# A change to a kernel

A Trainium2 kernel in Tile. Each change is traced through the code before it is run; then its result is given, and at the end why.

## The inputs

From the reference program:

~~~python
D_MODEL = 1024
BATCH = 1
SEQ = 512
DEPTH = 2
DEC_BATCH = 1
DEC_SEQ = 256
PAST_LEN = 128
N_EVEN = (DEPTH + 1) // 2
N_ODD = DEPTH // 2
HY_WIDTH = D_MODEL // 2
HY_SHORT = 3
HY_EMB = 33
HY_BANDS = (HY_EMB - 1) // 2
HY_FILT = 64
HY_INNER = 2
HY_MAX_DECAY = math.log(1e-2) / 0.3
HY_MIN_DECAY = math.log(1e-2) / 1.5
MLA_HEADS = 8
MLA_NOPE = 64
MLA_ROPE = 32
MLA_V = 64
MLA_Q_RANK = 384
MLA_KV_RANK = 256
ROPE_THETA = 10000.0
Q_BLOCK = 128
EVEN_IN = 3 * HY_WIDTH + MLA_Q_RANK + MLA_KV_RANK + MLA_ROPE
EVEN_MIX = HY_WIDTH + MLA_HEADS * MLA_V
CF_WIDTH = D_MODEL // 2
CF_KERNEL = 31
POOL_WIDTH = D_MODEL // 2
POOL_WINDOWS = (2, 4, 8, 16)
POOL_GROUP = POOL_WIDTH // len(POOL_WINDOWS)
ODD_IN = 2 * CF_WIDTH + POOL_WIDTH
ODD_MIX = CF_WIDTH + POOL_WIDTH
D_FF = 4 * D_MODEL
DN_ALPHA = (2 * DEPTH) ** 0.25
DN_BETA = (8 * DEPTH) ** -0.25
LN_EPS = 1e-5
RMS_EPS = 1e-6
kernel_name = 'hyena_mla_conformer_pool_deepnorm_encoder'
_first_inputs = setup_inputs
~~~

The reference program's inputs, by name, type and shape:

~~~text
x_prompt: float32 [1, 512, 1024]
x_sample: float32 [1, 256, 1024]
ev_w_in: float32 [1, 1024, 2208]
hy_conv_w: float32 [1, 3, 1536]
hy_conv_b: float32 [1, 1536]
hy_filt_w1: float32 [1, 33, 64]
hy_filt_b1: float32 [1, 64]
hy_filt_w_inner: float32 [1, 2, 64, 64]
hy_filt_b_inner: float32 [1, 2, 64]
hy_filt_freq: float32 [1, 64]
hy_filt_w_out: float32 [1, 64, 1024]
hy_skip: float32 [1, 512]
mla_q_norm: float32 [1, 384]
mla_w_uq: float32 [1, 384, 768]
mla_kv_norm: float32 [1, 256]
mla_w_ukv: float32 [1, 256, 1024]
ev_w_out: float32 [1, 1024, 1024]
od_w_in: float32 [1, 1024, 1536]
od_b_in: float32 [1, 1536]
cf_dw_w: float32 [1, 31, 512]
cf_dw_b: float32 [1, 512]
cf_ln_g: float32 [1, 512]
cf_ln_b: float32 [1, 512]
pool_w: float32 [1, 4, 128, 128]
pool_scale: float32 [1, 512]
od_w_out: float32 [1, 1024, 1024]
od_b_out: float32 [1, 1024]
ln1_g: float32 [2, 1024]
ln1_b: float32 [2, 1024]
mlp_w1: float32 [2, 1024, 4096]
mlp_w2: float32 [2, 4096, 1024]
ln2_g: float32 [2, 1024]
ln2_b: float32 [2, 1024]
~~~

## The kernel

This version passes the check below. Parts that the changes do not touch are left out, as marked.

~~~python
import math
from contextlib import ExitStack
import numpy as np
import concourse.bass as bass
import concourse.tile as tile
from concourse import mybir
from concourse.masks import make_identity
F32 = mybir.dt.float32
F32R = mybir.dt.float32r
AF = mybir.ActivationFunctionType
ALU = mybir.AluOpType
AX = mybir.AxisListType
P = 128
D = 1024
KD = D // P
LP, LS = 512, 256
T = LP + LS
NT = T // P
SEQS = ((0, LP), (LP, LS))
# ... lines 20 to 23 left out
QSCALE = float(96 ** -0.5)
CK = 31
PADC = CK // 2
WINS = (2, 4, 8, 16)
TWO_PI = 2.0 * math.pi
RC1 = 6.28125
# ... lines 30 to 37 stand in the diff
    return w.reshape(k // P, P, m // P, P).transpose(2, 1, 0, 3)
def _moving_units(w):
    k, n = w.shape
# ... lines 41 to 44 left out
def _constants():
    f = np.float32
    out = {}
    feats = np.zeros((P, T), f)
    decay = np.zeros((8, P, 512), f)
    dl = np.abs(np.linspace(math.log(1e-2) / 1.5, math.log(1e-2) / 0.3, 512)).astype(f)
    bands = np.linspace(1e-4, 15, 16).astype(f)[None, :]
    n = 0
    for s, (off, L) in enumerate(SEQS):
# ... lines 54 to 67 left out
        nj = h // P
        fw, inv = [], []
# ... lines 70 to 80 left out
    tab = np.ones((3, P, T), f)
    for off, L in SEQS:
# ... lines 83 to 89 left out
    sel = np.zeros((P, P), f)
# ... lines 91 to 93 left out
    rc = np.zeros((4, T), f)
    for g, w in enumerate(WINS):
        for off, L in SEQS:
            pos = np.arange(L)
            st, en = np.clip(pos - w // 2, 0, L), np.clip(pos + w // 2, 0, L)
# ... lines 99 to 101 left out
def _layout(i):
# ... lines 103 to 109 left out
    kr = w[:, 2176:]
    kr = np.concatenate([kr, kr[:, 16:], kr[:, :16], np.zeros((D, 64), w.dtype)], 1)
# ... lines 112 to 133 left out
    pad = lambda a: np.concatenate([a, np.zeros((a.shape[0], P - a.shape[1]), a.dtype)], 1)
    cols = [
        np.concatenate([_cols(g["hy_conv_w"][0][j]) for j in range(3)], 1),
# ... lines 137 to 149 stand in the diff
    for l in range(2):
        rows += [g["ln1_g"][l], g["ln1_b"][l], g["ln2_g"][l], g["ln2_b"][l]]
    out["rows"] = np.stack(rows + [g["od_b_out"][0]])
    out["skip"] = g["hy_skip"]
    fw = np.zeros((P, 3, P), out["cols"].dtype)
    fw[:33, 0, :64] = g["hy_filt_w1"][0]
# ... lines 156 to 158 left out
    fo = np.zeros((P, 1024), out["cols"].dtype)
# ... lines 160 to 162 left out
class _Encoder:
    def __init__(self, tc, d, outs):
        self.tc, self.nc, self.d, self.outs = tc, tc.nc, d, outs
        self.n = self.nw = 0
        self.nraw = {}
    def pool(self, name, bufs=1, side=None, space=None, reuse="tile"):
        kw = {}
        if side:
# ... lines 171 to 177 stand in the diff
        self.n += 1
# ... lines 179 to 185 stand in the diff
        elif eng == "pool":
            self.nc.gpsimd.tensor_copy(dst, src)
        else:
            self.nc.vector.tensor_copy(dst, src)
    def lo(self, dst, src, hi, eng="dve"):
        e = self.nc.vector if eng == "dve" else self.nc.gpsimd
        e.tensor_tensor(out=dst, in0=src, in1=hi.bitcast(F32), op=ALU.subtract)
    def split(self, h, l, src, he="act", le="dve"):
        self.hi(h, src, he)
        self.lo(l, src, h, le)
# ... lines 196 to 200 left out
    def weights(self, src, n=1024):
        with self.tc.high_priority():
            pool = self.ring()
            raw = self.raw(pool)
            self.nc.sync.dma_start(raw[:, :n], src)
            h = self.t(pool, [P, 1024], "wh", F32R)
            l = self.t(pool, [P, 1024], "wl", F32R)
            self.split(h[:, :n], l[:, :n], raw[:, :n])
        return h, l
    def mm3(self, out, a, b, start, stop):
        mm = self.nc.tensor.matmul
        mm(out, a[0], b[0], start=start, stop=False)
# ... lines 213 to 219 stand in the diff
            xs = [q[:, k % 4, off : off + n] for q in x[k // 4]]
            self.mm3(out, (wh[:, k], wl[:, k]), xs, k == 0, k == KD - 1)
    def quads(self, pool, tag="quad"):
        return [
            tuple(self.t(pool, [P, 4, T], tag, F32R) for _ in range(2)) for _ in range(2)
# ... lines 225 to 249 stand in the diff
                with self.pool("l2") as lp:
                    x = self.out_proj("w_oo", mix, (2, 3, 0, 1), xp2, 4, lp)
                xs.close()
                self.mlp(1, x, 6, None)
            tail.close()
    def setup(self):
# ... lines 256 to 272 stand in the diff
            self.nc.sync.dma_start(v, self.d["rows"][r + j : r + j + 1, :].to_broadcast([P, D]))
        return rows
    def newton(self, out, var, tmp, eng):
        nc = self.nc
        eng.tensor_tensor(out=tmp, in0=out, in1=out, op=ALU.mult)
        nc.vector.tensor_tensor(out=tmp, in0=tmp, in1=var, op=ALU.mult)
# ... lines 279 to 287 left out
    def stats(self, t, pool):
        nc = self.nc
        st = self.t(pool, [P, 2, 6], "st", bufs=2)
# ... lines 291 to 295 left out
    def layer_norm(self, t, rows, pool, xq):
        nc = self.nc
        acc, mv = self.acc[t], self.stats(t, pool)
        nb = mv[:, 3:4]
        nc.vector.tensor_scalar(out=nb, in0=mv[:, 0:1], scalar1=mv[:, 2:3], scalar2=-1.0, op0=ALU.mult, op1=ALU.mult)
        for h, eng in enumerate((nc.gpsimd, nc.vector)):
            sl = slice(h * 512, h * 512 + 512)
# ... lines 303 to 310 left out
        for h in (1, 0):
            ps = self.bank("a")
            for j in range(4):
                k = 4 * h + j
# ... lines 315 to 326 stand in the diff
                    for j in range(2):
                        k = 2 * kp + j
                        a = [q[:, k % 4, t * P : t * P + P] for q in mix[k // 4]]
                        b = [w[:, j * 512 : j * 512 + 512] for w in ws[kp]]
                        self.mm3(ps, a, b, i + j == 0, i == len(kps) - 1 and j == 1)
                av = self.acc[t][:, c * 512 : c * 512 + 512]
                nc.vector.scalar_tensor_tensor(out=av, in0=av, scalar=ALPHA, in1=ps, op0=ALU.mult, op1=ALU.add)
                if c == 1:
                    self.layer_norm(t, rows, lp, xq)
        return xq
    def mlp(self, l, x, row, xp):
        nc = self.nc
        w1, w2 = self.d[f"w1_{l}"], self.d[f"w2_{l}"]
        with self.pool("ml") as mp:
            rows = self.ln_rows(mp, row)
            xq = None
            hid = {}
            def up(ms):
                rs, wus = {}, {}
# ... lines 346 to 353 left out
                for m in ms:
                    h = self.t(mp, [P, T], "hh", F32R, bufs=8)
                    lo = self.t(mp, [P, T], "hl", F32R, bufs=8)
                    sq = self.t(mp, [P, T], "sq", bufs=2)
# ... lines 358 to 372 left out
            for e in range(9):
# ... lines 374 to 384 left out
                else:
                    if xp:
                        xq = self.quads(xp)
                    ws = [[self.weights(w2[c, 2 * e + j]) for j in range(2)] for c in range(2)]
                    for t in range(NT):
                        for c in range(2):
                            down_unit(e, c, t, ws[c])
                        self.layer_norm(t, rows, mp, xq)
            return xq
# ... lines 394 to 414 stand in the diff
        for k in range(KD):
            st = self.buf(eb)
            self.nc.sync.dma_start(st, self.d["xT"][k, :, :LP])
            self.split(x[k // 4][0][:, k % 4, :LP], x[k // 4][1][:, k % 4, :LP], st)
        for k in range(0, KD, 2):
            st = self.buf(eb).rearrange("p (k t) -> p k t", k=2)
            self.nc.sync.dma_start(st, self.d["xT"][k : k + 2, :, LP:].rearrange("k p t -> p k t"))
            h, l = (q[:, k % 4 : k % 4 + 2, LP:] for q in x[k // 4])
            self.split(h, l, st)
# ... lines 424 to 442 stand in the diff
            nc.vector.tensor_scalar(out=n, in0=n, scalar1=RMAGIC, scalar2=None, op0=ALU.subtract)
# ... lines 444 to 455 stand in the diff
        n = nj * L // 2
        m = [self.t(pool, [P, 2, n], f"m{s}{e}{q}", F32R) for q in "hl"]
        for f in range(2):
            raw = self.tmp(sp)[:, :n]
            self.nc.sync.dma_start(raw, self.d[f"mat{s}"][:, src, f * n : f * n + n])
            self.split(m[0][:, f], m[1][:, f], raw, "act", "pool")
# ... lines 462 to 480 stand in the diff
                    dec2 = dec
                    if e == 0 and j == 0:
                        dec2 = self.tmp(sp)
                        nc.sync.dma_start(dec2, d["decay"][6 + s])
# ... lines 485 to 491 stand in the diff
                    for name, op, dst in (("s", ALU.add, hs), ("d", ALU.subtract, hd)):
# ... lines 493 to 499 stand in the diff
                    yield
            self.mats[s] = [self.matrix(gp, s, e, e, sp) for e in range(2)]
            yield
            self.G.append([])
            for kt in range(nj):
                self.G[s].append(self.freq(s, kt, hs, hd, lambda q: self.gt[s][kt][q], sp))
                yield
    def freq(self, s, kt, c_in, s_in, out, sp):
        nc = self.nc
        nj = SEQS[s][1] // 256
        r = []
        for f, src in ((0, c_in), (1, s_in)):
            pss = []
            for e in range(2):
                ps = self.bank("b")
                mh, ml = self.mats[s][e]
                for j in range(nj):
                    a = [m[:, f, j, kt * P : kt * P + P] for m in (mh, ml)]
                    self.mm3(ps, a, src[e, j], j == 0, j == nj - 1)
                pss.append(ps)
            odd = self.tmp(sp)
            nc.scalar.activation(odd, pss[1], AF.Copy)
            lo_, mi_ = out(2 * f), out(2 * f + 1)
            nc.vector.tensor_tensor(out=lo_, in0=pss[0], in1=odd, op=ALU.add)
            if f == 0:
                nc.vector.tensor_tensor(out=mi_, in0=pss[0], in1=odd, op=ALU.subtract)
            else:
# ... lines 527 to 545 stand in the diff
                nc.vector.tensor_scalar(
                    out=var[:, off : off + n], in0=ps[:, :n], scalar1=1.0 / (cnt * P), scalar2=RMS_EPS,
                    op0=ALU.mult, op1=ALU.add,
                )
            nc.scalar.activation(rs, var, AF.Ln)
            nc.scalar.activation(rs, rs, AF.Exp, scale=-0.5)
            self.newton(rs, var, self.t(sp, [P, T], "fa", bufs=2), nc.gpsimd)
            for i in range(cnt):
# ... lines 554 to 622 stand in the diff
                nc.gpsimd.tensor_tensor(out=zc, in0=zc, in1=conv[s][2], op=ALU.mult)
                z[c].append(zc)
        for _ in side:
            pass
        self.zT = []
        for s, (off, L) in enumerate(SEQS):
            zt = {}
            for e in range(2):
                for j in range(L // 256):
                    ps = self.bank("b")
                    for c in range(4):
                        src = z[c][s].rearrange("p (t e) -> p e t", e=2)[:, e, j * P : j * P + P]
                        nc.tensor.transpose(ps[:, c * P : c * P + P], src, self.ident)
                    zh, zl = (self.buf(eb, F32R) for _ in range(2))
# ... lines 637 to 662 stand in the diff
                    p1 = self.tmp(sp)
                    p2 = self.tmp(sp)
                    tt(V, p1, a, g, ALU.mult)
                    tt(G_, p2, b, q, ALU.mult)
                    tt(V, p1, p1, p2, ALU.subtract)
# ... lines 668 to 672 left out
                outs = []
                for o, a, b, op in (
                    (t1, ya, yb, ALU.add), (t2, wa, wb, ALU.subtract),
                    (gr, ya, yb, ALU.subtract), (gm, wa, wb, ALU.add),
                ):
                    tt(V, o, a, b, op)
# ... lines 679 to 692 stand in the diff
                x0 = self.x0[c][:, off : off + L].rearrange("p (t e) -> p e t", e=2)
                V.tensor_tensor(out=x0, in0=x0, in1=ps[:, :L].rearrange("p (e t) -> p e t", e=2), op=ALU.mult)
                src = self.x0[c][:, off : off + L]
# ... lines 696 to 729 stand in the diff
            if o == 0:
                w[p] = self.weights(d["w_qk"][p])
                wk = [v[:, 768:].rearrange("p (k m) -> p k m", k=2) for v in w[p]]
                for off, n in SEQS:
                    ps = self.bank("a")
                    for k in range(2):
                        self.mm3(
                            ps[:, :n], [v[:, k] for v in wk], [c[:, 3 + k, off : off + n] for c in cn], k == 0, k == 1
                        )
                    for kk, (a, b) in zip(K[p % 2], ((0, 64), (64, 128))):
                        self.split(kk[0][a:b, off : off + n], kk[1][a:b, off : off + n], ps[a:b, :n])
            wq = [v[:, :768].rearrange("p (h k m) -> p h k m", h=2, k=3) for v in w[p]]
            qf = self.t(ap, [P, T], "qf", bufs=1)
            q = [self.t(ap, [P, T], f"q{i}", F32R, bufs=2) for i in range(2)]
            for off, n in SEQS:
                ps = self.bank("a")
                for k in range(3):
                    self.mm3(
                        ps[:, :n], [v[:, o, k] for v in wq], [c[:, k, off : off + n] for c in cn], k == 0, k == 2
                    )
                nc.vector.tensor_tensor(
                    out=qf[:, off : off + n], in0=ps[:, :n], in1=tab[o][:, off : off + n], op=ALU.mult
                )
            self.split(q[0], q[1], qf, "act", "pool")
# ... lines 754 to 765 stand in the diff
                in1=mx.unsqueeze(2).to_broadcast([P, NT, P]),
                op=ALU.mult,
# ... lines 768 to 773 stand in the diff
            if hd < 7:
                nxt = prep(hd + 1)
            if o == 0:
                op = self.t(ap, [P, T], "op", bufs=1)
                rs = self.t(ap, [P, T], "rs", bufs=1)
# ... lines 779 to 801 stand in the diff
        nc.scalar.activation(rs[a : a + 64, off : off + L], po[b : b + 64, :L], AF.Copy)
        nc.scalar.activation(op[a : a + 64, off : off + L], po[a : a + 64, :L], AF.Copy)
# ... lines 804 to 809 stand in the diff
                df.append(self.pool_in(op, x, j))
            mix = self.quads(xp)
            for j in range(4):
                self.pool_out(op, df[j], j, mix[1])
            for c in range(2):
                bo = self.t(op, [P, 512], "nv", bufs=4)
                sl = slice(c * 512, c * 512 + 512)
# ... lines 817 to 822 left out
    def conformer_tile(self, op, x, j):
        nc, d = self.nc, self.d
        W = T + 3 * PADC
# ... lines 826 to 830 left out
        for off, n in SEQS:
# ... lines 832 to 836 left out
        for i, (off, n) in enumerate(SEQS):
# ... lines 838 to 862 left out
    def conformer_norm(self, op, co, mix):
        nc = self.nc
        for i, (off, L) in enumerate(SEQS):
            nq = L // P
            nt = []
            for t in range(nq):
                ps = self.bank("a")
                c0 = off + PADC * i + t * P
                for j in range(4):
                    nc.tensor.transpose(ps[:, j * P : j * P + P], co[j][:, c0 : c0 + P], self.ident)
                st = self.t(op, [P, 6], "st", bufs=2)
# ... lines 874 to 886 left out
    def pool_in(self, op, x, g):
        nc, d = self.nc, self.d
        PD = 8
        W = T + 3 * PD
# ... lines 891 to 893 left out
        wu = self.weights(d["w_oi"][8 + g])
        for i, (off, n) in enumerate(SEQS):
# ... lines 896 to 899 left out
        rc = self.t(op, [P, T], "rcn", bufs=1)
        nc.sync.dma_start(rc, d["rcount"][g : g + 1, :].to_broadcast([P, T]))
        cur, lo, hi = u, 0, W
        sh = [(1, 0), (1, 1), (2, 2), (4, 4)]
# ... lines 904 to 912 left out
        for i, (off, n) in enumerate(SEQS):
# ... lines 914 to 924 left out
        dh = self.t(op, [P, T], "dh", F32R, bufs=1)
        dl = self.t(op, [P, T], "dl", F32R, bufs=1)
        self.split(dh, dl, df)
        for off, n in SEQS:
# ... lines 929 to 945 left out
    outs = []
# ... lines 947 to 953 left out
~~~

## The check

Each version is built for the chip and then run in the instruction-level simulator with its race detector on. The run must end, and the outputs must be finite and agree with the reference within bounds. A version can fail by a data race, a semaphore race, a deadlock, NaN or inf, wrong values, a read of memory that it has not written, or a refusal by the build. The simulator fills memory that was never written with NaN and refuses most reads of bytes that still belong to an earlier tile. Tile gives a tile its slot at its first write; tiles of one tag take their slots in the order in which the code first writes them, while other ready work may be reordered; a deadlock over slots is found when the kernel is built.

## Change 1, to the kernel above

~~~diff
--- before.py
+++ after.py
@@ -30,8 +30,8 @@
 RC2 = float(np.float32(TWO_PI - RC1))
 RMAGIC = 12582912.0
 GRP = ((0, 384), (384, 384))
-C_CW, C_CB, C_QN, C_KN, C_BI = 0, 36, 48, 51, 53
-C_DW, C_DB, C_CG, C_CBB, C_PS, C_FI = 65, 189, 193, 197, 201, 205
+C_CW, C_CB, C_QN, C_KN, C_FI = 0, 36, 48, 51, 53
+C_BI, C_DW, C_DB, C_CG, C_CBB, C_PS = 57, 69, 193, 197, 201, 205
 NCOL = 209
 def _feature_units(w):
     k, m = w.shape
@@ -137,13 +137,13 @@
         _cols(g["hy_conv_b"][0]),
         _cols(g["mla_q_norm"][0]),
         _cols(g["mla_kv_norm"][0]),
+        pad(np.stack([g["hy_filt_b1"][0], *g["hy_filt_b_inner"][0], g["hy_filt_freq"][0]])).T,
         _cols(g["od_b_in"][0])[:, order],
         g["cf_dw_w"][0].T.reshape(4, P, CK).transpose(1, 0, 2).reshape(P, 4 * CK),
         _cols(g["cf_dw_b"][0]),
         _cols(g["cf_ln_g"][0]),
         _cols(g["cf_ln_b"][0]),
         _cols(g["pool_scale"][0]),
-        pad(np.stack([g["hy_filt_b1"][0], *g["hy_filt_b_inner"][0], g["hy_filt_freq"][0]])).T,
     ]
     out["cols"] = np.concatenate(cols, 1)
     rows = []
@@ -171,7 +171,7 @@
             kw["side"] = side
         if space is not None:
             kw["space"] = space
-        else:
+        if space != bass.MemoryType.DRAM:
             kw["reuse_waits"] = reuse
         return self.tc.tile_pool(name=name, bufs=bufs, **kw)
     def t(self, pool, shape, tag, dt=F32, bufs=None):
@@ -179,7 +179,10 @@
         kw = {} if bufs is None else {"bufs": bufs}
         return pool.tile(shape, dt, tag=tag, name=f"{tag}_{self.n}", **kw)
     def bank(self, tag):
-        return self.t(self.psum, [P, 512], tag)
+        return self.t(self.psum, [P, 512], tag, bufs=self.banks[tag])
+    def psum_pool(self, stack, **banks):
+        self.banks = banks
+        self.psum = stack.enter_context(self.pool("ps", space=bass.MemoryType.PSUM))
     def hi(self, dst, src, eng="act"):
         if eng == "act":
             self.nc.scalar.activation(dst, src, AF.Copy)
@@ -213,7 +216,12 @@
         mm(out, a[0], b[1], start=False, stop=False)
         mm(out, a[1], b[0], start=False, stop=stop)
     def col(self, c):
+        c -= self.col0
         return self.cols[:, c : c + 1]
+    def load_cols(self, pool, a, b):
+        self.col0 = a
+        self.cols = self.t(pool, [P, b - a], "cols")
+        self.nc.sync.dma_start(self.cols, self.d["cols"][:, a:b])
     def feature_tile(self, out, wu, x, off, n):
         wh, wl = (w.rearrange("p (k m) -> p k m", k=KD) for w in wu)
         for k in range(KD):
@@ -225,25 +233,22 @@
         ]
     def run(self):
         tc = self.tc
-        with self.pool("cp") as self.cp, self.pool("ps", 4, space=bass.MemoryType.PSUM) as self.psum, self.pool(
-            "dr", space=bass.MemoryType.DRAM
-        ) as self.dr:
+        with self.pool("cp") as self.cp, self.pool("dr", space=bass.MemoryType.DRAM) as self.dr:
             self.setup()
             tail = ExitStack()
             ra = tail.enter_context(self.pool("ra", 2))
             self.rings, self.nraw[ra] = [ra], 2
             with self.pool("mx", 4, side="right") as mx:
                 mix = self.even_mixer(mx)
+                self.psum_pool(tail, a=4, b=4)
                 tok = tail.enter_context(self.pool("tok"))
                 rb = tail.enter_context(self.pool("rb", 3))
-                self.rings, self.nraw[rb] = [ra, rb, ra, rb, rb], 1
+                self.rings, self.nraw[rb], self.nw = [ra, ra, rb, rb, rb], 1, 4
                 xs = ExitStack()
                 xp = xs.enter_context(self.pool("xp", 4))
                 self.acc = [self.t(tok, [P, D], f"acc{t}") for t in range(NT)]
-                for t in range(NT):
-                    self.nc.sync.dma_start(self.acc[t], self.d["xtok"][t])
                 with self.pool("l1") as lp:
-                    x = self.out_proj("w_eo", mix, (0, 1, 2, 3), xp, 0, lp)
+                    x = self.out_proj("w_eo", mix, (0, 1, 2, 3), xp, 0, lp, True)
             x = self.mlp(0, x, 2, xp)
             mix = self.odd_mixer(x, xp)
             with self.pool("xp2", 4, side="right") as xp2:
@@ -256,17 +261,9 @@
         nc, cp = self.nc, self.cp
         self.ident = self.t(cp, [P, P], "ident")
         make_identity(nc, self.ident)
-        self.cols = self.t(cp, [P, NCOL], "cols")
-        nc.sync.dma_start(self.cols, self.d["cols"])
+        self.load_cols(cp, 0, C_BI)
         self.ones = self.t(cp, [P, P], "ones", F32R)
-        self.nones = self.t(cp, [P, P], "nones", F32R)
         nc.scalar.activation(self.ones, self.ident, AF.Copy, scale=0.0, bias=1.0)
-        nc.scalar.activation(self.nones, self.ident, AF.Copy, scale=0.0, bias=-1.0)
-        self.sel = self.t(cp, [P, P], "sel", F32R)
-        with self.pool("su") as su:
-            sel = self.t(su, [P, P], "self")
-            nc.sync.dma_start(sel, self.d["sel"])
-            nc.vector.tensor_copy(self.sel, sel)
     def ln_rows(self, pool, r):
         rows = [self.t(pool, [P, D], f"row{j}") for j in range(2)]
         for j, v in enumerate(rows):
@@ -315,12 +312,16 @@
                 nc.tensor.transpose(ps[:, j * P : j * P + P], acc[:, k * P : k * P + P], self.ident)
             src = ps.rearrange("p (j t) -> p j t", j=4)
             self.split(xq[h][0][:, :, t * P : t * P + P], xq[h][1][:, :, t * P : t * P + P], src)
-    def out_proj(self, wname, mix, kps, xp, row, lp):
+    def out_proj(self, wname, mix, kps, xp, row, lp, first=False):
         nc = self.nc
-        rows = self.ln_rows(lp, row)
         xq = self.quads(xp)
         for c in range(2):
             ws = {kp: self.weights(self.d[wname][c, kp]) for kp in kps}
+            if first:
+                for t in range(NT):
+                    nc.sync.dma_start(self.acc[t][:, c * 512 : c * 512 + 512], self.d["xtok"][t][:, c * 512 : c * 512 + 512])
+            if c == 1:
+                rows = self.ln_rows(lp, row)
             for t in range(NT):
                 ps = self.bank("b")
                 for i, kp in enumerate(kps):
@@ -394,21 +395,29 @@
     def even_mixer(self, mx):
         nc, d = self.nc, self.d
         x = self.quads(mx)
-        self.spill = self.t(self.dr, [P, 6, T], "spill")
-        with self.pool("eb") as eb:
+        self.spill = [self.t(self.dr, [P, 6, T], f"spill{q}") for q in "hl"]
+        with self.pool("eb") as eb, ExitStack() as es:
+            self.psum_pool(es, a=4, b=4)
+            self.h3 = self.t(eb, [P, T], "f3")
+            self.fo = self.t(eb, [P, 1024], "fo")
+            self.gt = [[[self.t(eb, [P, 512], f"g{s}{kt}{q}") for q in range(4)] for kt in range(2 - s)] for s in range(2)]
             with self.pool("s1") as sp:
-                self.load_x(x, eb)
-                self.filter_net(eb, sp)
-                self.mla_in(x, sp)
+                wu = self.weights(d["w_mla"][5])
+                with self.tc.high_priority():
+                    self.load_x(x, eb)
+                self.mla_in(x, eb, sp, wu, self.filter_net(eb, sp))
             with self.pool("s2") as sp:
-                self.hyena_in(x, eb, sp, self.filter_freq(eb, sp))
+                self.x0 = [self.t(sp, [P, T], f"x0{c}") for c in range(4)]
+                self.tmp(sp)
+                gates = self.hyena_in(x, eb, sp, self.filter_freq(eb, sp))
                 mix = self.quads(mx)
-                self.hyena_freq(eb, sp, mix[0])
-        with self.pool("at") as ap:
+                self.hyena_freq(eb, sp, mix[0], gates)
+        with self.pool("at") as ap, ExitStack() as es:
+            self.psum_pool(es, a=2, s=2, b=2, o=2)
             self.attention(ap, mix[1])
         return mix
     def tmp(self, sp):
-        return self.t(sp, [P, 512], "tp", bufs=6)
+        return self.t(sp, [P, 512], "tp", bufs=5)
     def buf(self, pool, dt=F32):
         return self.t(pool, [P, 512], "zy", dt, bufs=16)
     def load_x(self, x, eb):
@@ -424,19 +433,19 @@
     def filter_net(self, gp, sp):
         nc, d = self.nc, self.d
         self.mats = [None, None]
-        self.gt = [[[self.t(gp, [P, 512], f"g{s}{kt}{q}") for q in range(4)] for kt in range(2 - s)] for s in range(2)]
-        h = self.t(sp, [P, T], "fh", bufs=2)
-        nc.sync.dma_start(h, d["feats"])
-        fw = self.t(sp, [P, 3, P], "fw")
+        h = [self.buf(gp)[:, :n] for off, n in SEQS]
+        for v, (off, n) in zip(h, SEQS):
+            nc.sync.dma_start(v, d["feats"][:, off : off + n])
+        fw = self.buf(gp)[:, : 3 * P].rearrange("p (i m) -> p i m", i=3)
         nc.sync.dma_start(fw, d["filt_w"])
         fb = self.t(sp, [P, 3], "fb")
         freq = self.col(C_FI + 3)
         nc.vector.tensor_scalar(out=fb, in0=self.cols[:, C_FI : C_FI + 3], scalar1=freq, scalar2=None, op0=ALU.mult)
         for i in range(3):
             arg = self.t(sp, [P, T], "fa", bufs=2)
-            for off, n in GRP:
+            for v, (off, n) in zip(h, SEQS):
                 ps = self.bank("b")
-                nc.tensor.matmul(ps[:, :n], fw[:, i], h[:, off : off + n], start=True, stop=True)
+                nc.tensor.matmul(ps[:, :n], fw[:, i], v, start=True, stop=True)
                 nc.scalar.activation(arg[:, off : off + n], ps[:, :n], AF.Identity, bias=fb[:, i : i + 1], scale=freq)
             n = self.t(sp, [P, T], "fn", bufs=1)
             nc.vector.tensor_scalar(out=n, in0=arg, scalar1=1.0 / TWO_PI, scalar2=RMAGIC, op0=ALU.mult, op1=ALU.add)
@@ -444,12 +453,15 @@
             nc.vector.scalar_tensor_tensor(out=arg, in0=n, scalar=-RC1, in1=arg, op0=ALU.mult, op1=ALU.add)
             nc.vector.scalar_tensor_tensor(out=arg, in0=n, scalar=-RC2, in1=arg, op0=ALU.mult, op1=ALU.add)
             nc.vector.tensor_scalar(out=arg, in0=arg, scalar1=-3.1415925, scalar2=3.1415925, op0=ALU.max, op1=ALU.min)
-            h = self.t(sp, [P, T], "fh", bufs=2)
-            nc.scalar.activation(h, arg, AF.Sin)
-        self.h3 = [self.t(gp, [P, T], f"f3{q}", F32R) for q in "hl"]
-        for off, L in SEQS:
-            v = [q[:, off : off + L].rearrange("p (e t) -> p e t", e=2) for q in self.h3]
-            self.split(v[0], v[1], h[:, off : off + L].rearrange("p (t e) -> p e t", e=2))
+            if i < 2:
+                h = [self.buf(gp)[:, :n] for off, n in SEQS]
+            for v, (off, n) in zip(h, SEQS):
+                a = arg[:, off : off + n]
+                if i == 2:
+                    v = self.h3[:, off : off + n].rearrange("p (e t) -> p e t", e=2)
+                    a = a.rearrange("p (t e) -> p e t", e=2)
+                nc.scalar.activation(v, a, AF.Sin)
+            yield
     def matrix(self, pool, s, e, src, sp):
         L = SEQS[s][1]
         nj = L // 256
@@ -462,19 +474,19 @@
         return [v.rearrange("p f (j k) -> p f j k", j=nj) for v in m]
     def filter_freq(self, gp, sp):
         nc, d = self.nc, self.d
-        fo = self.weights(d["filt_o"])
+        fo = self.fo
+        nc.sync.dma_start(fo, d["filt_o"])
         self.G = []
         i = 0
         for s, (off, L) in enumerate(SEQS):
             nj = L // 256
             hs, hd = {}, {}
-            sk = self.tmp(sp)[0:1, :]
+            sk = self.buf(gp)[0:1, :]
             nc.sync.dma_start(sk, d["skip"])
-            nc.vector.tensor_scalar(out=sk, in0=sk, scalar1=1.0 / L, scalar2=None, op0=ALU.mult)
             for e in range(2):
                 for j in range(nj):
                     col = off + e * (L // 2) + j * P
-                    a = [q[:, col : col + P] for q in self.h3]
+                    a = self.h3[:, col : col + P]
                     dec = self.tmp(sp)
                     nc.sync.dma_start(dec, d["decay"][i])
                     i += 1
@@ -485,7 +497,7 @@
                     kk = []
                     for q in range(2):
                         ps = self.bank("b")
-                        self.mm3(ps, a, [w[:, q * 512 : q * 512 + 512] for w in fo], True, True)
+                        nc.tensor.matmul(ps, a, fo[:, q * 512 : q * 512 + 512], start=True, stop=True)
                         kv = self.tmp(sp)
                         nc.vector.tensor_tensor(out=kv, in0=ps, in1=(dec, dec2)[q], op=ALU.mult)
                         kk.append(kv)
@@ -493,7 +505,9 @@
                         v = self.tmp(sp)
                         nc.gpsimd.tensor_tensor(out=v, in0=kk[0], in1=kk[1], op=op)
                         if name == "s" and e == 0 and j == 0:
-                            nc.vector.tensor_tensor(out=v[0:1, :], in0=v[0:1, :], in1=sk, op=ALU.add)
+                            nc.vector.scalar_tensor_tensor(
+                                out=v[0:1, :], in0=sk, scalar=1.0 / L, in1=v[0:1, :], op0=ALU.mult, op1=ALU.add
+                            )
                         hh, hl = (self.buf(gp, F32R) for _ in range(2))
                         self.split(hh, hl, v)
                         dst[e, j] = (hh, hl)
@@ -527,19 +541,26 @@
                 nc.vector.tensor_tensor(out=mi_, in0=odd, in1=pss[0], op=ALU.subtract)
             r += [lo_, mi_]
         return r
-    def mla_in(self, x, sp):
+    def mla_in(self, x, eb, sp, wu, side):
         nc, d = self.nc, self.d
-        groups = (("k", C_KN, 3, 2), ("q", C_QN, 0, 3))
+        groups = ((C_QN, 0, 3, "cq"), (C_KN, 3, 2, "ck"))
+        for tag, n in (("sv", 2), ("fn", 1), ("fa", 2), ("ck", 2), ("cq", 3)):
+            self.t(sp, [P, T], tag, bufs=n)
         todo = []
-        def finish(cf, c0, i0, cnt, sqs):
-            ss = [self.bank("b") for _ in SEQS]
-            for ps, (off, n) in zip(ss, SEQS):
-                for i, sq in enumerate(sqs):
+        def save(i, v):
+            h = self.t(sp, [P, T], "sv", bufs=2)
+            self.split(h.bitcast(F32R), v.bitcast(F32R), v)
+            for q in range(2):
+                nc.sync.dma_start(self.spill[q][:, i], (h, v)[q])
+        def squares(ss, sq, first, last):
+            with self.tc.high_priority():
+                for ps, (off, n) in zip(ss, SEQS):
                     for q in range(2):
                         nc.tensor.matmul(
                             ps[:, :n], self.ones, sq[q][:, off : off + n],
-                            start=i + q == 0, stop=i == cnt - 1 and q == 1,
+                            start=first and q == 0, stop=last and q == 1,
                         )
+        def finish(cf, c0, i0, cnt, ss):
             rs = self.t(sp, [P, T], "fn")
             var = self.t(sp, [P, T], "fa", bufs=2)
             for ps, (off, n) in zip(ss, SEQS):
@@ -554,69 +575,88 @@
                 nc.vector.scalar_tensor_tensor(
                     out=cf[i], in0=cf[i], scalar=self.col(c0 + i), in1=rs, op0=ALU.mult, op1=ALU.mult
                 )
-                nc.sync.dma_start(self.spill[:, i0 + i], cf[i])
-        for nm, c0, i0, cnt in groups:
-            cf = [self.t(sp, [P, T], "cf", bufs=5) for i in range(cnt)]
-            sqs = []
+                save(i0 + i, cf[i])
+        late = []
+        tab = {off: self.buf(eb)[:, :n] for off, n in SEQS}
+        for off, n in SEQS:
+            nc.sync.dma_start(tab[off], d["ropetab"][2][:, off : off + n])
+        st = self.buf(eb)[:, :P]
+        nc.sync.dma_start(st, d["sel"])
+        sel = self.t(sp, [P, P], "sel", F32R)
+        nc.vector.tensor_copy(sel, st)
+        kr = self.t(sp, [P, T], "fa", bufs=2)
+        kh = self.t(sp, [P, T], "sqh", F32R, bufs=2)
+        kl = self.t(sp, [P, T], "sql", F32R, bufs=2)
+        for off, n in SEQS:
+            ps = self.bank("a")
+            self.feature_tile(ps[:, :n], wu, x, off, n)
+            nc.vector.tensor_tensor(out=kr[:, off : off + n], in0=ps[:, :n], in1=tab[off][:, :n], op=ALU.mult)
+        self.split(kh, kl, kr)
+        def rope_key():
+            ko = [self.t(sp, [P, T], "sqh", F32R, bufs=2), self.t(sp, [P, T], "sql", F32R, bufs=2)]
+            for off, n in SEQS:
+                ps = self.bank("a")
+                nc.tensor.matmul(ps[:, :n], sel, kh[:, off : off + n], start=True, stop=False)
+                nc.tensor.matmul(ps[:, :n], sel, kl[:, off : off + n], start=False, stop=True)
+                self.split(*(v[:, off : off + n] for v in ko), ps[:, :n])
+            for q in range(2):
+                nc.sync.dma_start(self.spill[q][:, 5], ko[q].bitcast(F32))
+        for c0, i0, cnt, tag in groups:
+            cf = [self.t(sp, [P, T], tag, bufs=cnt) for i in range(cnt)]
+            ss = [self.bank("b") for _ in SEQS]
             for i in range(cnt):
                 wu = self.weights(d["w_mla"][i0 + i])
-                sh = self.t(sp, [P, T], "sqh", F32R, bufs=3)
                 for off, n in SEQS:
                     ps = self.bank("a")
                     self.feature_tile(ps[:, :n], wu, x, off, n)
                     nc.scalar.activation(cf[i][:, off : off + n], ps[:, :n], AF.Copy)
-                sq = self.t(sp, [P, T], "fa", bufs=2)
-                sl = self.t(sp, [P, T], "sql", F32R, bufs=3)
-                nc.scalar.activation(sh, cf[i], AF.Square)
-                nc.gpsimd.tensor_tensor(out=sq, in0=cf[i], in1=cf[i], op=ALU.mult)
-                self.lo(sl, sq, sh)
-                sqs.append((sh, sl))
+                if i0 + i == 0:
+                    rope_key()
+                next(side, None)
+                if late:
+                    squares(*late.pop())
                 if todo:
                     finish(*todo.pop())
-            todo.append((cf, c0, i0, cnt, sqs))
-        wu = self.weights(d["w_mla"][5])
-        tab = self.t(sp, [P, T], "fh", bufs=2)
-        nc.sync.dma_start(tab, d["ropetab"][2])
-        kr = self.t(sp, [P, T], "fa", bufs=2)
-        kh = self.t(sp, [P, T], "sqh", F32R, bufs=3)
-        kl = self.t(sp, [P, T], "sql", F32R, bufs=3)
-        for off, n in SEQS:
-            ps = self.bank("a")
-            self.feature_tile(ps[:, :n], wu, x, off, n)
-            nc.vector.tensor_tensor(out=kr[:, off : off + n], in0=ps[:, :n], in1=tab[:, off : off + n], op=ALU.mult)
+                sh = self.t(sp, [P, T], "sqh", F32R, bufs=2)
+                sl = self.t(sp, [P, T], "sql", F32R, bufs=2)
+                nc.scalar.activation(sh, cf[i], AF.Square)
+                nc.gpsimd.tensor_tensor(out=sl.bitcast(F32), in0=cf[i], in1=cf[i], op=ALU.mult)
+                self.lo(sl, sl.bitcast(F32), sh)
+                late.append((ss, (sh, sl), i == 0, i == cnt - 1))
+            todo.append((cf, c0, i0, cnt, ss))
+        squares(*late.pop())
         finish(*todo.pop())
-        self.split(kh, kl, kr)
-        ko = self.t(sp, [P, T], "fn")
-        for off, n in SEQS:
-            ps = self.bank("a")
-            nc.tensor.matmul(ps[:, :n], self.sel, kh[:, off : off + n], start=True, stop=False)
-            nc.tensor.matmul(ps[:, :n], self.sel, kl[:, off : off + n], start=False, stop=True)
-            nc.scalar.activation(ko[:, off : off + n], ps[:, :n], AF.Copy)
-        nc.sync.dma_start(self.spill[:, 5], ko)
     def hyena_in(self, x, eb, sp, side):
         nc, d = self.nc, self.d
-        self.x0 = [self.t(sp, [P, T], f"x0{c}") for c in range(4)]
-        tmp = [lambda: self.t(sp, [P, 512], "zc0", bufs=8), lambda: self.t(sp, [P, 256], "zc1", bufs=5)]
+        tmp = [lambda: self.t(sp, [P, 512], "zc0", bufs=8), lambda: self.t(sp, [P, 256], "zc1", bufs=4)]
         z = []
+        def unit(m, dst):
+            wu = self.weights(d["w_hy"][m])
+            w = [self.col(C_CW + 12 * j + m) for j in range(3)]
+            for s, (off, n) in enumerate(SEQS):
+                ps = self.bank("a")
+                self.feature_tile(ps[:, :n], wu, x, off, n)
+                v = dst[s]
+                nc.scalar.activation(v, ps[:, :n], AF.Identity, bias=self.col(C_CB + m), scale=w[1])
+                nc.vector.scalar_tensor_tensor(
+                    out=v[:, 1:n], in0=ps[:, : n - 1], scalar=w[0], in1=v[:, 1:n], op0=ALU.mult, op1=ALU.add
+                )
+                nc.vector.scalar_tensor_tensor(
+                    out=v[:, : n - 1], in0=ps[:, 1:n], scalar=w[2], in1=v[:, : n - 1], op0=ALU.mult, op1=ALU.add
+                )
+        def gates():
+            for c in range(4):
+                unit(c, [self.x0[c][:, off : off + n] for off, n in SEQS])
+                yield
         for c in range(4):
             conv = [{}, {}]
-            for br in (1, 2, 0):
-                m = 4 * br + c
-                wu = self.weights(d["w_hy"][m])
-                w = [self.col(C_CW + 12 * j + m) for j in range(3)]
-                for s, (off, n) in enumerate(SEQS):
-                    ps = self.bank("a")
-                    self.feature_tile(ps[:, :n], wu, x, off, n)
-                    v = self.x0[c][:, off : off + n] if br == 0 else tmp[s]()
-                    nc.scalar.activation(v, ps[:, :n], AF.Identity, bias=self.col(C_CB + m), scale=w[1])
-                    nc.vector.scalar_tensor_tensor(
-                        out=v[:, 1:n], in0=ps[:, : n - 1], scalar=w[0], in1=v[:, 1:n], op0=ALU.mult, op1=ALU.add
-                    )
-                    nc.vector.scalar_tensor_tensor(
-                        out=v[:, : n - 1], in0=ps[:, 1:n], scalar=w[2], in1=v[:, : n - 1], op0=ALU.mult, op1=ALU.add
-                    )
-                    conv[s][br] = v
-                next(side, None)
+            for br in (1, 2):
+                v = [self.t(eb, [P, n], f"ze{s}", bufs=2) if c == 0 else tmp[s]() for s, (_, n) in enumerate(SEQS)]
+                unit(4 * br + c, v)
+                for s in range(2):
+                    conv[s][br] = v[s]
+                for _ in range(2):
+                    next(side, None)
             z.append([])
             for s in range(2):
                 zc = conv[s][1]
@@ -637,26 +677,18 @@
                     self.split(zh, zl, ps)
                     zt[e, j] = (zh, zl)
             self.zT.append(zt)
-    def hyena_freq(self, gp, sp, mix):
+        return gates()
+    def hyena_freq(self, gp, sp, mix, gates):
         nc, d = self.nc, self.d
-        Z = [
-            [
-                self.freq(
-                    s, kt, self.zT[s], self.zT[s],
-                    lambda q: self.t(sp, [P, 512], f"zc{s}", bufs=8 - 3 * s), sp,
-                )
-                for kt in range(L // 256)
-            ]
-            for s, (off, L) in enumerate(SEQS)
-        ]
         tt = lambda e, o, a, b, op: e.tensor_tensor(out=o, in0=a, in1=b, op=op)
         V, G_ = nc.vector, nc.gpsimd
+        Y = [{}, {}]
         for s, (off, L) in enumerate(SEQS):
-            h, nj = L // 2, L // 256
-            inv = [self.matrix(gp, s, 0, 2, sp), self.mats[s][1]]
-            Y = {}
-            for kt in range(nj):
-                zr, zm, sr, sm = Z[s][kt]
+            for kt in range(L // 256):
+                zr, zm, sr, sm = self.freq(
+                    s, kt, self.zT[s], self.zT[s],
+                    lambda q: self.t(sp, [P, 512], "zc0", bufs=8), sp,
+                )
                 gr, gm, br, bm = self.G[s][kt]
                 yy = []
                 for a, b, g, q in ((zr, sr, gr, br), (zm, sm, gm, bm)):
@@ -679,14 +711,19 @@
                     yh, yl = (self.buf(gp, F32R) for _ in range(2))
                     self.split(yh, yl, o)
                     outs.append((yh, yl))
-                Y[kt] = outs
+                Y[s][kt] = outs
+                next(gates)
+        next(gates)
+        for s, (off, L) in enumerate(SEQS):
+            h, nj = L // 2, L // 256
+            inv = [self.matrix(gp, s, 0, 2, sp), self.mats[s][1]]
             for c in range(4):
                 ps = self.bank("a")
                 for e in range(2):
                     n = 0
                     for kt in range(nj):
                         for f in range(2):
-                            a = [y[:, c * P : c * P + P] for y in Y[kt][2 * e + f]]
+                            a = [y[:, c * P : c * P + P] for y in Y[s][kt][2 * e + f]]
                             b = [m[:, f, kt] for m in inv[e]]
                             self.mm3(ps[:, e * h : e * h + h], a, b, n == 0, n == 2 * nj - 1)
                             n += 1
@@ -696,34 +733,20 @@
                 self.split(mix[0][:, c, off : off + L], mix[1][:, c, off : off + L], src)
     def attention(self, ap, mix):
         nc, d = self.nc, self.d
-        st = self.t(ap, [P, 6, T], "V0")
-        for i in (3, 4, 5, 0, 1, 2):
-            nc.sync.dma_start(st[:, i], self.spill[:, i])
         cn = [self.t(ap, [P, 5, T], f"cn{q}", F32R) for q in "hl"]
         K = [[[self.t(ap, [P, T], f"K{r}{i}{q}", F32R) for q in "hl"] for i in range(2)] for r in range(2)]
+        for i in (3, 4, 0, 1, 2):
+            for q in range(2):
+                nc.sync.dma_start(cn[q][:, i].bitcast(F32), self.spill[q][:, i])
+        nc.scalar.activation(self.ones, self.ident, AF.Copy, scale=0.0, bias=-1.0)
         tab = []
-        for i in range(2):
-            tb = self.t(ap, [P, T], f"tab{i}")
-            nc.sync.dma_start(tb, d["ropetab"][i])
+        for r in range(2):
+            tb = self.t(ap, [P, T], f"tab{r}")
+            nc.sync.dma_start(tb, d["ropetab"][r])
             tab.append(tb)
-        self.split(cn[0][:, 3:], cn[1][:, 3:], st[:, 3:5])
-        self.split(cn[0][:, :3], cn[1][:, :3], st[:, :3])
-        for r in range(2):
             for kk, (a, b) in zip(K[r], ((64, 128), (0, 64))):
-                self.split(kk[0][a:b], kk[1][a:b], st[a:b, 5])
-        wv = [w.rearrange("p (k n) -> p k n", k=2) for w in self.weights(d["w_v"])]
-        V = [self.t(ap, [P, NT, 4, 192], f"V{q}", F32R) for q in range(2)]
-        for t in range(NT):
-            ps = self.bank("a")
-            for k in range(2):
-                a = [c[:, 3 + k, t * P : t * P + P] for c in cn]
-                self.mm3(ps, a, [w[:, k] for w in wv], k == 0, k == 1)
-            src = ps.rearrange("p (j o n) -> p j o n", j=4, o=2)
-            for o in range(2):
-                dh, dl = (v[:, t, :, 128 * o : 128 * o + 64] for v in V)
-                self.split(dh, dl, src[:, :, o])
-            nc.scalar.activation(V[0][:, t, :, 64:128], src[:, :, 0], AF.Copy, scale=0.0, bias=1.0)
-            nc.scalar.activation(V[1][:, t, :, 64:128], src[:, :, 0], AF.Copy, scale=0.0)
+                for q in range(2):
+                    nc.sync.dma_start(kk[q][a:b].bitcast(F32), self.spill[q][a:b, 5])
         w = {}
         def prep(hd):
             p, o = hd // 2, hd % 2
@@ -754,12 +777,12 @@
             mx = self.t(ap, [P, NT], "mx", bufs=2)
             for off, L in SEQS:
                 for j in range(off // P, (off + L) // P):
-                    ps = self.bank("a")
+                    ps = self.bank("s")
                     nc.tensor.matmul(
                         ps[:, :L], q[0][:, j * P : j * P + P], K[p % 2][o][0][:, off : off + L], start=True, stop=True
                     )
                     nc.vector.reduce_max(mx[:, j : j + 1], ps[:, :L], axis=AX.X)
-            dg = self.t(ap, [P, NT, P], "dg", F32R, bufs=1)
+            dg = self.t(ap, [P, NT, P], "dg", F32R, bufs=2)
             nc.gpsimd.tensor_tensor(
                 out=dg,
                 in0=self.ident.unsqueeze(1).to_broadcast([P, NT, P]),
@@ -768,6 +791,21 @@
             )
             return q, dg
         nxt = prep(0)
+        wv = [w.rearrange("p (k n) -> p k n", k=2) for w in self.weights(d["w_v"])]
+        V = [self.t(ap, [P, NT, 4, 192], f"V{q}", F32R) for q in range(2)]
+        for t in range(NT):
+            ps = self.bank("b")
+            for k in range(2):
+                a = [c[:, 3 + k, t * P : t * P + P] for c in cn]
+                self.mm3(ps, a, [w[:, k] for w in wv], k == 0, k == 1)
+            src = ps.rearrange("p (j o n) -> p j o n", j=4, o=2)
+            dh, dl = (v[:, t].rearrange("p j (o n) -> p j o n", o=3) for v in V)
+            self.split(dh[:, :, ::2], dl[:, :, ::2], src)
+            for v, c in ((dh, 1.0), (dl, 0.0)):
+                nc.gpsimd.tensor_scalar(
+                    out=v[:, :, 1], in0=self.ident[:, :64].unsqueeze(1).to_broadcast([P, 4, 64]),
+                    scalar1=0.0, scalar2=c, op0=ALU.mult, op1=ALU.add,
+                )
         for hd in range(8):
             p, o = hd // 2, hd % 2
             q, dg = nxt
@@ -779,23 +817,37 @@
             for off, L in SEQS:
                 self.attend(ap, V, K[p % 2][o], q, dg, op, rs, p, o, off, L)
             if o == 1:
-                nc.vector.reciprocal(rs, rs)
-                nc.gpsimd.tensor_tensor(out=op, in0=op, in1=rs, op=ALU.mult)
+                if p < 3:
+                    rc = self.t(ap, [2 * NT, P], "rc", bufs=1)
+                    for i in range(2):
+                        nc.sync.dma_start(
+                            rc[i * NT : i * NT + NT], rs[64 * i : 64 * i + 1].rearrange("o (j q) -> (o j) q", q=P)
+                        )
+                    nc.vector.reciprocal(rc, rc)
+                    dr = self.t(self.dr, [2, T], "rd", bufs=2)
+                    nc.sync.dma_start(dr.rearrange("o (j q) -> (o j) q", q=P), rc)
+                    for i in range(2):
+                        nc.sync.dma_start(rs[64 * i : 64 * i + 64], dr[i : i + 1].to_broadcast([64, T]))
+                    nc.gpsimd.tensor_tensor(out=op, in0=op, in1=rs, op=ALU.mult)
+                else:
+                    nc.vector.reciprocal(rs, rs)
+                    nc.vector.tensor_tensor(out=op, in0=op, in1=rs, op=ALU.mult)
                 self.split(mix[0][:, p], mix[1][:, p], op)
     def attend(self, ap, V, K, q, dg, op, rs, p, o, off, L):
         nc = self.nc
         t0 = off // P
-        po = self.bank("b")
+        po = self.bank("o")
         for j in range(t0, t0 + L // P):
             ps = self.bank("b")
             a = [k[:, j * P : j * P + P] for k in K]
-            nc.tensor.matmul(ps[:, :L], self.nones, dg[:, t0 : t0 + L // P], start=True, stop=False)
+            nc.tensor.matmul(ps[:, :L], self.ones, dg[:, t0 : t0 + L // P], start=True, stop=False)
             self.mm3(ps[:, :L], a, [v[:, off : off + L] for v in q], False, True)
-            pf = self.t(ap, [P, 512], "pf", bufs=2)
             ph = self.t(ap, [P, 512], "ph", F32R, bufs=2)
             pl = self.t(ap, [P, 512], "pl", F32R, bufs=2)
+            pf = pl.bitcast(F32)
+            nc.scalar.activation(ph[:, :L], ps[:, :L], AF.Exp, scale=QSCALE)
             nc.scalar.activation(pf[:, :L], ps[:, :L], AF.Exp, scale=QSCALE)
-            self.split(ph[:, :L], pl[:, :L], pf[:, :L])
+            self.lo(pl[:, :L], pf[:, :L], ph[:, :L])
             v = [w[:, j, p, 64 * o : 64 * o + P] for w in V]
             self.mm3(po[:, :L], v, (ph[:, :L], pl[:, :L]), j == t0, j == t0 + L // P - 1)
         a, b = (0, 64) if o == 0 else (64, 0)
@@ -804,6 +856,7 @@
     def odd_mixer(self, x, xp):
         nc, d = self.nc, self.d
         with self.pool("od", side="right") as op:
+            self.load_cols(op, C_BI, NCOL)
             co, df = [], []
             for j in range(4):
                 co.append(self.conformer_tile(op, x, j))
~~~

### Trace

1. Hunks in order.
   - Column constants move `C_FI` to 53 and shift the rest; `cols` is reordered to match.
   - `reuse_waits` now also goes to PSUM pools; `bank` takes per-tag counts (a4+b4, or a2+s2+b2+o2).
   - `col` subtracts `col0`; `load_cols` loads 0..56 first and 57..208 in `od`.
   - `run` and `out_proj` reorder pools, rings, `acc` loads and rows.
   - `even_mixer`, `filter_net` and `mla_in` interleave; `spill` becomes a high/low pair.
   - `filter_freq` uses an fp32 matmul; `hyena_in` defers the gate branch; `hyena_freq` holds all `Y` before the inverse.
   - `attention` loads split data, flips `ones` to -1, adds an `rc`/`rd` reciprocal path and a two-pass Exp.

2. Columns. CW 0..35, CB 36..47, QN 48..50, KN 51..52, FI four columns 53..56, BI twelve 57..68, DW 124 columns 69..192, DB 193, CG 197, CBB 201, PS 205..208. The sum is 209 = `NCOL`. `filter_net` slices `self.cols[:, C_FI : C_FI + 3]` raw while `col0` is 0, so it is right. In `odd_mixer` `load_cols(op, C_BI, NCOL)` sets `col0` to 57. Whether the unprinted conformer lines slice `cols` raw cannot be read here.

3. PSUM. Each `[P, 512]` fp32 tile is 2 KiB, one bank. 4+4 = 8 and 2+2+2+2 = 8. The even mixer's first pool closes with `es` before the attention pool opens, and that closes before the tail one opens. Every tag requested has a count: attention uses a, s, b, o; the others use a and b.

4. `mla_in` and its side generator. `filter_net` yields three times; `next(side, None)` is called five times, so trip 2 writes `h3` by the third unit. Are the sums of squares complete? Group q: unit 0 leaves `late` with first=True; unit 1 pops it; unit 2 pops the second; group k's unit 0 pops the third (last=True), then `finish(*todo.pop())` runs. Group k's own end is `squares(*late.pop())` before the last `finish`. Both complete. Bank b: filter i=0 takes 2, i=1 takes 2, q's `ss` 2, filter i=2 takes 2, k's `ss` 2; at most the two `ss` are held long, so four suffice. Two open groups sit in different banks, so no `first_mm` clears another's bits, which is what the Trainium skill's PSUM page warns of.

5. `sqh`/`sql`, two slots: `kh`, `ko`, then `sh` of unit 0 needs `kh` back. `rope_key()` is written in unit 0 before `sh`, so its matmuls release `kh`. `fa`: `kr`, filter `arg`s, `var` plus newton scratch; at most two live. `save` computes h from v, then `self.lo` overwrites v with v-h elementwise in place at the same addresses, and both halves go to `spill`. The values are right. The unwritten tiles declared at the top take no slot.

6. Filter. `h3` is written through an `(e t)` view, and `col = off + e * (L // 2) + j * P` reads that layout. `sk` scaled by 1/L is now folded into the `scalar_tensor_tensor`. `zy` for s=0: `sk` plus 2·2·2·2 = 16 tiles, 17 in all; the 17th needs `sk`, last read before the first `hh` is written. This does not block. `tp` with five: dec, dec2, two kv, v; the sixth takes dec's slot, read already. Side yields are 7+4 = 11 against 16 `next` calls, and the remainder loop drains anyway.

7. `zc1` with four slots: c1 br1, br2, c2 br1, br2, then c3 br1 needs c1 br2, read by the product `zc`. c3 br2 needs c2 br2. Both are freed. `ze` holds c=0's pair.

8. `hyena_freq`, the tightest place: can `zy` deadlock? `zT` holds 8+4 = 12 of 16. Y[0][0] needs 8: t1 and t2 take the four free ones; gr and gm wait for zT[0], released by the matmuls of freq(0,1). Those need four b banks, freed when freq(0,0) is evacuated, which needs no `zy`. Then zT[0]'s eight slots serve gr, gm of kt 0 and t1, t2 of kt 1. The remaining four of kt 1 wait for zT[1], released by freq(1,0)'s matmuls, ready once b drains.

9. Now all 16 hold Y[0], and Y[1][0] needs 8. Their release is the s=0 inverse, written later. It needs `inv`, an a bank and the gates' `x0`; none waits on Y[1][0]. `matrix` needs `tp` for raw, written after Y[1][0]'s temporaries. If t1 and t2 are `tp` tiles (lines 668-672 are left out), two of five stay held and three remain for raw. Other ready work may pass the blocked splits, so the chain moves. It rests on reordering, and is a real risk.

10. Gates. `next(gates)` runs at three `kt` trips plus once: units 0..3, each body before its yield, so four `x0` tiles are written before the inverse multiplies them. x is last read there, so the `mx` slots for `mix[0]` free before its first write.

11. Attention. `cn` and the rope halves of K come from `spill[q]`, 0..5 all written. The flip of `ones` is a write after the mixer's sums; Tile orders it, and `attend` wants -1. V: with o=3, `::2` hits columns 0..63 and 128..191 and index 1 hits 64..127: all 192 written, by GpSimd from SBUF only. `pf` aliases `pl`: ph = Exp, pf = Exp, then pl = pf - ph in place. This is the same arithmetic as the former split.

12. Reciprocal path. For o=0 sums land in rs[0:64], for o=1 in rs[64:128], each row identical within its half. Rows 0 and 64 go to `rc[0:6]` and `rc[6:12]`; `rc` is 12×128, all written. `dr` has the same 2×768 order, broadcast back by half. Tile orders each DMA by its tiles. The source view `rs[...].rearrange("o (j q) -> (o j) q")` has dim 0 stepping 128 elements in one partition; the DMA page says partitions come from dim 0. Does the builder fold the size-1 `o` safely? The printed lines do not decide it; flat addressing yields the intended bytes, 6·128 = 768 inside one row.

13. `out_proj`: `first` loads each half of `acc` before its c pass reads it, and `rows` exists at c == 1 before `layer_norm`. Rings: `nw` = 4 with a five-entry list and counts set; no conflict is seen.

14. Weighing: no certain fault. Ranked risks are the `(o j)` SBUF view (refusal or misaddressing), then the `zy` cycle (deadlock), then unprinted raw uses of `cols`. The riskiest new access that closes is Y[1][0] waiting on Y[0], closed by the s=0 inverse reading only `Y[s][kt]` with s=0. The forecast is a pass.

Verdict before the run: it passes the check (chance of passing: 72 in 100).

### Result

The version was refused by the build.

~~~text
ValueError: I-2708: neuron-cc cannot compile the DMA traced at kernel.py:823. Its source access pattern on rs_476_2462 is [[128, 6], [1, 128]] ([step, count] in elements, after Bass reshaped it to match the other side), starting at element 0. Dim 0 has a step of 128, but dim 0 on SB visits partitions, which are 768 elements apart in this tensor. To stay inside one partition, make that partition dim 0 with a count of 1 and put the steps in later dims, for example tile[p : p + 1, :].rearrange("o (a b) -> o a b", b=...). To visit several partitions, step a multiple of 768 elements, or issue one DMA for each step of dim 0.
  line 1005, in kernel: r = _run(nc, [{f"in_{k}": a for k, a in arrays.items()}], core_ids=[0])
~~~

## Trying a fix

Step 12 of the trace found this: the source view of `rs` puts `j` in dim 0. The message's [[128, 6], [1, 128]] is that view, with `NT` = 6 blocks 128 elements apart, while partitions of `rs` lie `T` = 768 apart.

~~~diff
--- before.py
+++ after.py
@@ -821,7 +821,8 @@
                     rc = self.t(ap, [2 * NT, P], "rc", bufs=1)
                     for i in range(2):
-                        nc.sync.dma_start(
-                            rc[i * NT : i * NT + NT], rs[64 * i : 64 * i + 1].rearrange("o (j q) -> (o j) q", q=P)
-                        )
+                        for j in range(NT):
+                            nc.sync.dma_start(
+                                rc[i * NT + j : i * NT + j + 1], rs[64 * i : 64 * i + 1, j * P : j * P + P]
+                            )
                     nc.vector.reciprocal(rc, rc)
                     dr = self.t(self.dr, [2, T], "rd", bufs=2)
~~~

Each DMA now has one partition and one run of 128 elements on both sides, so no dim 0 steps inside a partition. The twelve copies fill the same 12 rows of `rc` in the same order, and no tile or byte is added. The `dr` reshape lies in DRAM and stays. The main risk is a fault hidden behind the refusal, such as a numerical bound. Chance of passing: 83 in 100.

The patched version was refused by the build.

~~~text
DOES NOT COMPILE: [INTERNAL_ERROR] [NCC_INLA001] Unhandled exception with message: === BIR verification failed ===
Reason: Instruction output is consumed by FP32r matmult I-411 but is not rounded to FP32r
Instruction: I-333
Opcode: TensorTensor
Instruction Source: (TensorTensor: I-333)Source Kernel "kernel:"File "kernel.py",line 623
Output index: 0
Argument AP:
Access Pattern: [[768,128],[1,768]]
Offset: 0
Memory Location: {sql_78_331}@SB<0,170880>(128x3072)#Internal DebugInfo: <sql_78_331||[128, 768]>
[cut]
~~~

### A second try, on top of the first

The refusal of the `rs` view is gone, and a fault it hid shows. Line 623 is the GpSimd product of `cf[i]` with itself: it writes `sl.bitcast(F32)`, the named `sql` tile, [[768,128],[1,768]] at offset 0. `self.lo` then overwrites all of it as F32R, yet the verifier still counts I-333 as feeding FP32r matmul I-411, likely one in `squares`. The change dropped the separate `sq` and aliased it. The message is cut after its first frames. The product needs its own F32 tile, and the two-slot tag `fa` held it before. `pf = pl.bitcast(F32)` is the same slip. The sync DMAs that fill `cn` and `K` write through F32 views too. Issued from GpSimd they may cast to F32R, by the Trainium skill's DMA page.

~~~diff
--- before.py
+++ after.py
@@ -621,6 +621,7 @@
                 sl = self.t(sp, [P, T], "sql", F32R, bufs=2)
                 nc.scalar.activation(sh, cf[i], AF.Square)
-                nc.gpsimd.tensor_tensor(out=sl.bitcast(F32), in0=cf[i], in1=cf[i], op=ALU.mult)
-                self.lo(sl, sl.bitcast(F32), sh)
+                sq = self.t(sp, [P, T], "fa", bufs=2)
+                nc.gpsimd.tensor_tensor(out=sq, in0=cf[i], in1=cf[i], op=ALU.mult)
+                self.lo(sl, sq, sh)
                 late.append((ss, (sh, sl), i == 0, i == cnt - 1))
             todo.append((cf, c0, i0, cnt, ss))
@@ -738,5 +739,5 @@
         for i in (3, 4, 0, 1, 2):
             for q in range(2):
-                nc.sync.dma_start(cn[q][:, i].bitcast(F32), self.spill[q][:, i])
+                nc.gpsimd.dma_start(cn[q][:, i], self.spill[q][:, i])
         nc.scalar.activation(self.ones, self.ident, AF.Copy, scale=0.0, bias=-1.0)
         tab = []
@@ -747,5 +748,5 @@
             for kk, (a, b) in zip(K[r], ((64, 128), (0, 64))):
                 for q in range(2):
-                    nc.sync.dma_start(kk[q][a:b].bitcast(F32), self.spill[q][a:b, 5])
+                    nc.gpsimd.dma_start(kk[q][a:b], self.spill[q][a:b, 5])
         w = {}
         def prep(hd):
@@ -846,5 +847,5 @@
             ph = self.t(ap, [P, 512], "ph", F32R, bufs=2)
             pl = self.t(ap, [P, 512], "pl", F32R, bufs=2)
-            pf = pl.bitcast(F32)
+            pf = self.t(ap, [P, 512], "pf", bufs=1)
             nc.scalar.activation(ph[:, :L], ps[:, :L], AF.Exp, scale=QSCALE)
             nc.scalar.activation(pf[:, :L], ps[:, :L], AF.Exp, scale=QSCALE)
~~~

Every printed writer of these matmul operands now writes F32R. `sq` adds no slot: it shares the two-slot tag `fa`, and in group k's unit 0 `finish` takes its two `fa` tiles earlier in code order and releases them. `pf` adds 2 KiB; with `dg` up 3 KiB and `rc` 0.5 KiB, against 4 KiB of old `pf` and about 1.6 KiB less in `cp`, attention stays just under its former total. The halves were rounded before the spill, so the cast should keep them. The main risk is the casting DMA. Chance of passing: 70 in 100.

The patched version passed the check.

The pass confirms that the patched version builds and agrees with the reference in the simulator; it was not run on a chip. The row copies and the separate `sq` close the two reported faults. `self.lo` writes all of `sl` in either form, so the separate `sq` meets the build's rounding rule and is not meant to change a value. The patch gives up the aliasing of `sq` and `pf`, and one of the two `pf` slots that the kernel had before the change. No run tested alone whether `pf` would have been refused.

## Why change 1 failed

The rule for the first fault is the one that the message and the Trainium skill's DMA page share: on SBUF, dim 0 alone picks the partition. Before the change no DMA read `rs`; `nc.vector.reciprocal(rs, rs)` worked in place.

The second rule rests on the build's message and the runs: the result of a computation such as `tensor_tensor`, written into a tile that an FP32r matmul reads, has to be rounded to FP32r, even where a later instruction overwrites all of it. Separate F32 tiles for `sq` and `pf` kept to it before.

On a chip. The build refuses this version, so no program exists and nothing reaches a chip.

The trace in hindsight. Step 12 reached the place and wrote the exact pattern, "dim 0 stepping 128 elements in one partition", but closed it with "The printed lines do not decide it; flat addressing yields the intended bytes". That assumed flat indexing inside an SBUF tile, although step 12 itself had just said that partitions come from dim 0. The printed line `rs = self.t(ap, [P, T], "rs", bufs=1)` was enough to decide it. Step 14 ranked this view as the first risk, yet said "no certain fault" and forecast a pass.

The second fault was in no step. Step 11 noted that `pf` aliases `pl` and checked only the arithmetic, and no step looked at the same aliasing in `sl.bitcast(F32)`, where the build counts the dtype of the overwritten write too.

The `zy` wait of steps 8 and 9 and the raw uses of `cols` are not faults that the check finds: the patched version leaves those lines as they were and passes. Step 11's "by GpSimd from SBUF only" holds for index 1 alone: the `::2` columns are written by `self.split` from the PSUM tile `ps`, on the scalar and vector engines.

To carry over. When a change reshapes one SBUF row in a DMA, write out the [step, count] list and check that dim 0 steps whole rows of that tile or has a count of 1. A merge such as `(o j)` with `o` = 1 puts an in-row step in the partition place, though the same view on a DRAM tile is legal. When a change aliases a scratch value onto an FP32r matmul operand, check the dtype of each write to that tile, overwritten ones included.
